# A change to a kernel

A Trainium2 kernel in Tile. Each change is traced through the code before it is run; then its result is given, and at the end why.

## The inputs

From the reference program:

~~~python
D_MODEL = 1024
BATCH = 1
SEQ = 256
DEPTH = 2
GRID_W = 64
ROPE_THETA = 10000.0
Q_BLOCK = 128
EPS = 1e-6
GQA_HEADS = 8
GQA_KV_HEADS = 2
GQA_GROUP = GQA_HEADS // GQA_KV_HEADS
GQA_HEAD_DIM = D_MODEL // 16
GQA_Q_W = GQA_HEADS * GQA_HEAD_DIM
GQA_KV_W = GQA_KV_HEADS * GQA_HEAD_DIM
MLA_HEADS = 8
MLA_NOPE_DIM = D_MODEL // 16
MLA_ROPE_DIM = D_MODEL // 32
MLA_V_DIM = D_MODEL // 16
MLA_QK_DIM = MLA_NOPE_DIM + MLA_ROPE_DIM
MLA_Q_RANK = (3 * D_MODEL) // 8
MLA_KV_RANK = D_MODEL // 4
MLA_OUT_W = MLA_HEADS * MLA_V_DIM
D_FF = 4 * D_MODEL
SPLIT_SIZES = (GQA_Q_W, GQA_KV_W, GQA_KV_W, MLA_Q_RANK, MLA_KV_RANK, MLA_ROPE_DIM, 2 * D_MODEL)
IN_W = sum(SPLIT_SIZES)
SPLIT_POINTS = [int(v) for v in np.cumsum(SPLIT_SIZES)[:-1]]
CHUNK = 64
RET_HEADS = 4
RET_DK = 64
RET_DV = 64
RET_THETA = 10000.0
DIFF_HEADS = 4
DIFF_DK = 64
DIFF_DV = 2 * DIFF_DK
ROPE_THETA_2 = 500000.0
ROPE_DIMS = DIFF_DK // 4
GLA_HEADS = 4
GLA_DK = 32
GLA_DV = 64
GLA_RANK = 16
N_GROUPS = 8
def setup_inputs(seed=0):
    out = dict(first_inputs(seed))
    for name, value in second_inputs(seed + 1).items():
        if name != "x":
            out[name + "_2"] = value
    return out
def setup_inputs(seed=0):
    import zlib
    import numpy as np
    out = dict(_drawn_inputs(seed))
    spreads = {}
    factors = {'b_mod_2': 2.992,
     'norm1_g_2': 8.0,
     'norm2_g_2': 5.113,
     'ret_norm_g_2': 8.0,
     'diff_q_g_2': 8.0,
     'diff_k_g_2': 8.0,
     'lam_q1_2': 8.0,
     'lam_k1_2': 8.0,
     'lam_q2_2': 8.0,
     'lam_k2_2': 8.0,
     'diff_sub_g_2': 8.0,
     'gla_w_a2_2': 3.653,
     'gla_b_a_2': 8.0,
     'gla_norm_g_2': 8.0,
     'router_b_2': 3.259}
    for name, (base, spread) in spreads.items():
        noise = np.random.default_rng([zlib.crc32(name.encode()), seed]).standard_normal(out[name].shape)
        drawn = base * np.exp(spread * noise) if base else spread * noise
        out[name] = jnp.asarray(drawn.astype(out[name].dtype))
    for name, factor in factors.items():
        out[name] = (out[name] * factor).astype(out[name].dtype)
    return out
~~~

## The kernel

This version passes the check below. Parts that the changes do not touch are left out, as marked.

~~~python
import math
from contextlib import ExitStack
import numpy as np
import concourse.bass as bass
import concourse.tile as tile
from concourse import mybir
from concourse._compat import with_exitstack
F = mybir.dt.float32
R = mybir.dt.float32r
BF = mybir.dt.bfloat16
I32 = mybir.dt.int32
U8 = mybir.dt.uint8
AF = mybir.ActivationFunctionType
OP = mybir.AluOpType
AX = mybir.AxisListType
PSUM = bass.MemoryType.PSUM
S, D, DEPTH, DFF = 256, 1024, 2, 4096
EPS = 1e-6
NE, NG, CAP = 32, 8, 64
NBLK = 8
# ... lines 21 to 33 left out
    def add(self, name, a):
        a = _f32(a).reshape(128, -1)
        self.cols[name] = (self.n, self.n + a.shape[1])
        self.parts.append(a)
        self.n += a.shape[1]
def _rope_axial(dim):
    half = dim // 2
    rows = S // 64
    row = np.repeat(np.arange(rows, dtype=np.float32), 64)
    col = np.tile(np.arange(64, dtype=np.float32), rows)
    inv = np.power(np.float32(10000.0), -np.arange(0, half, 2, dtype=np.float32) / np.float32(half)).astype(np.float32)
# ... lines 45 to 47 left out
    q = half // 2
    sg = np.ones(dim, np.float32)
    sg[:q] = -1
    sg[half:half + q] = -1
    tt = lambda a: a.reshape(2, 128, dim).transpose(1, 0, 2)
    return tt(c), tt(s * sg)
def constants():
# ... lines 55 to 57 left out
    b.add("ones", np.ones((128, 128)))
    b.add("tri", i[:, None] < i[None, :])
    ca, sa = _rope_axial(64)
    cb, sb = _rope_axial(32)
# ... lines 62 to 64 left out
    b.add("sinB", sb)
# ... lines 66 to 80 left out
        same = (i[:, None] // blk) == (i[None, :] // blk)
# ... lines 82 to 92 left out
    b.add("iota1", np.ones((128, 1)) * np.arange(1, 129)[None, :])
    b.add("gdesc", np.ones((128, 1)) * (8 - np.arange(8))[None, :])
    b.add("tri4", np.ones((128, 1)) * (np.arange(4)[None, :] < np.arange(4)[:, None]).reshape(1, 16))
    b.add("eidx", np.ones((128, 1)) * np.arange(32)[None, :])
    b.add("invf", np.ones((128, 1)) * _f32(INV_RET + INV_DIFF)[None, :])
# ... lines 98 to 114 left out
NROW = _n
@with_exitstack
def build(ctx, tc, I, out, cols, cols2, dbg=None):
# ... lines 118 to 120 left out
    cst = ctx.enter_context(tc.tile_pool(name="cst", bufs=1))
    big = ctx.enter_context(tc.tile_pool(name="big", bufs=1))
    wk = ctx.enter_context(tc.tile_pool(name="wk", bufs=1))
    ps = ctx.enter_context(tc.tile_pool(name="ps", bufs=1, space=PSUM))
    ctx.enter_context(tc.manual_schedule())
    def bank():
        return ps.tile([128, 512], F, name="bank", tag="bank", bufs=8)
    def mm(o, a, b, start, stop=False):
        pe.matmul(o, a, b, start=start, stop=stop, skip_group_check=True)
    def warm(n):
        p = bank()
        for _ in range(n):
            mm(p[:, :128], ident, ident, True, True)
    def small(w, dt=F, name="sm"):
        return wk.tile([128, w], dt, name=name, tag="sm%d" % w, bufs=6)
    def t2(shape=(128, 512), dt=F, name="t2"):
        return wk.tile(list(shape), dt, name=name, tag="t2", bufs=NT2)
# ... lines 138 to 141 left out
    st = {"issued": 0, "live": 0, "work": 0, "reserve": 0, "mod": 0, "due": 0, "ffn": False}
    gst = {"next": 0, "use": 0}
    tiles, when = {}, {}
    def add(name, src, k, n, split=None):
        jobs[name] = len(stream)
        stream.append((name, src, k, n, split))
    both = []
# ... lines 149 to 154 stand in the diff
                if len(both) == 2:
                    for ks, c in [(slice(a, a + TK), slice(0, n)) for a in range(0, k, TK)] if k == 8 else [
                            (slice(0, k), slice(0, 512)), *[(slice(a, a + KQ), slice(512, n)) for a in range(0, k, KQ)]]:
                        for a, b in both:
                            nc.sync.dma_start(a[:, ks, c], b[:, ks, c])
# ... lines 160 to 171 left out
    def slot(name, shape, dt=F):
        st["work"] += 1
        assert st["live"] + st["work"] <= NSLOT, (name, st)
        return big.tile(shape, dt, name=name, tag="slot", bufs=NSLOT)
    def free(n=1):
        st["work"] -= n
        pump()
    def reserve(n):
        st["reserve"] = n
        pump()
# ... lines 182 to 191 left out
    def plan():
        late = []
        for name, _, k, n, split in stream:
# ... lines 195 to 199 left out
            elif split and split != "turns":
                for kk, c0, c1 in split:
                    grans.append((name, kk, c0, c1))
    def ahead(limit):
        while gst["next"] < min(limit, len(grans)):
            name, kk, c0, c1 = grans[gst["next"]]
# ... lines 206 to 209 left out
            hi = wk.tile([128, 512], R, name="wh", tag="wh", bufs=NSPLIT)
            lo = wk.tile([128, 512], R, name="wl", tag="wl", bufs=NSPLIT)
            act.activation(hi[:, :n], src, AF.Copy)
            gt[gst["next"]] = (hi, lo)
            low.append((lo[:, :n], src, hi[:, :n].bitcast(F), gst["next"]))
            gst["next"] += 1
# ... lines 216 to 218 left out
    def low_part():
        if low:
            a, b, c, _ = low.pop(0)
            dve.tensor_tensor(a, b, c, op=OP.subtract)
    def gran(name, kk, c0):
        i = gst["use"]
        assert grans[i][:3] == (name, kk, c0), (grans[i], name, kk, c0)
        ahead(i + NSPLIT)
# ... lines 227 to 233 left out
        if st["mod"]:
            st["due"] += st["mod"]
            if st["due"] >= 1:
                st["due"] -= 1
                next(mod_gen)
# ... lines 239 to 243 left out
    def tok_part(name, kk, c0, c1, ah, al, k, outs, start, stop):
        wh, wl = gran(name, kk, c0)
        n = c1 - c0
        for t in range(2):
            mm3(outs[t], ah[:, k, t * 128:(t + 1) * 128], al[:, k, t * 128:(t + 1) * 128],
                wh[:, :n], wl[:, :n], start, stop)
    def chan_part(name, kk, c0, c1, bh, bl, k, banks, start, stop):
        wh, wl = gran(name, kk, c0)
        for c in range((c1 - c0) // 128):
            o = banks[c // 2][:, (c % 2) * 256:(c % 2) * 256 + 256]
            s = start and c % 2 == 0
            sl = slice(c * 128, (c + 1) * 128)
            mm(o, wh[:, sl], bh[:, k], s)
            mm(o, wh[:, sl], bl[:, k], False)
            mm(o, wl[:, sl], bh[:, k], False, stop)
    x = cst.tile([128, 2, D], F, name="x")
    for t in range(2):
        nc.sync.dma_start(x[:, t], I["x"][t * 128:(t + 1) * 128, :])
    C = cst.tile([128, I["cst"].shape[1]], F, name="C")
    act.dma_start(C[:, :128], I["cst"][:, :128])
    def K(name, *shape):
        a, b = cols[name]
        v = C[:, a:b]
        if len(shape) == 2:
            v = v.rearrange("p (a b) -> p a b", b=shape[1])
        return v
    sumI = K("sumI")
    ident, ones, tri = K("ident"), K("ones"), K("tri")
# ... lines 272 to 274 left out
    rows = cst.tile([128, DEPTH, NROW], F, name="rows")
    cact = cst.tile([128, 8], F, name="cact")
    def load_vec(l):
        raw = t2((128, 128), name="raw")
        pool.memset(raw, 0.0)
        for nm, w in VEC:
            o = VOFF[nm]
            if w == 1:
                for h in range(2):
                    nc.sync.dma_start(raw[o:o + 1, h * 64:h * 64 + 64], I[nm][l:l + 1, :])
                continue
            nc.sync.dma_start(raw[o:o + w, :], I[nm][l:l + 1, :].rearrange("o (r c) -> (o r) c", c=128))
# ... lines 287 to 291 left out
    def load_rows():
        for nm, w in ROWS:
            o = ROFF[nm][0]
            src = I[nm]
# ... lines 296 to 341 left out
    def rstd(ss, n, late=False):
# ... lines 343 to 350 left out
        dve.tensor_scalar(i, v.bitcast(I32), 1, None, op0=OP.logical_shift_right)
        dve.tensor_scalar(r.bitcast(I32), i, -1.0, 1597463007.0, op0=OP.mult, op1=OP.add)
        for _ in range(3):
# ... lines 354 to 361 left out
    def to_pair(hi, lo, src, scale=None):
# ... lines 363 to 369 left out
        for _ in norm_steps(*a, **kw):
            pass
    def norm_steps(src, dg, n, hi, lo, A, B=None):
# ... lines 373 to 397 left out
    def x_stats(steps=False):
        ss = small(4)
        def quarter(h, t):
            sumsq(ss[:, h * 2 + t:h * 2 + t + 1], x[:, t, h * 512:(h + 1) * 512], True)
        def total():
            s2 = small(2)
# ... lines 404 to 443 left out
    class Post:
# ... lines 445 to 447 left out
        def half(self, h):
            for t in range(2):
                sumsq(self.ss[:, h * 2 + t:h * 2 + t + 1], self.acc[t][h], True)
            for t in range(2):
                self.ag[h, t] = t2(name="ag")
                dve.tensor_tensor(self.ag[h, t], self.acc[t][h], self.gain[:, h * 512:(h + 1) * 512], op=OP.mult)
        def add(self, sq=None):
            s2 = small(2)
            pool.tensor_tensor(s2, self.ss[:, 0:2], self.ss[:, 2:4], op=OP.add)
            if sq is not None:
                pool.tensor_tensor(s2, s2, sq[1], op=OP.mult)
            r = rstd(s2, D)
            if sq is not None:
                pool.tensor_tensor(r, r, sq[0], op=OP.mult)
            for h in range(2):
                for t in range(2):
                    sl = slice(h * 512, (h + 1) * 512)
                    dve.scalar_tensor_tensor(x[:, t, sl], self.ag[h, t], r[:, t:t + 1], x[:, t, sl], op0=OP.mult, op1=OP.add)
    def next_norm(steps, n=2):
        for _ in range(n):
# ... lines 468 to 502 left out
    def rows_of(ap):
        return ap.rearrange("(p k) n -> p k n", p=128)
    def kp(ap):
# ... lines 506 to 523 left out
    def stream_first(l):
# ... lines 525 to 534 left out
        half = [(k, c, c + 512) for c in (0, 512) for k in range(4)]
# ... lines 536 to 554 left out
        nm, su = small(2), small(2)
        dve.tensor_reduce(nm, S3, axis=AX.X, op=OP.max, negate=True)
# ... lines 557 to 566 left out
    def attention(n, qk, heads_of, pair, vsrc, fill):
        Sb, PD, PT, full_, PS, cnt = {}, {}, {}, [], {}, {}
# ... lines 569 to 608 left out
    def first_layer(l):
# ... lines 610 to 618 left out
        before = next_norm(norm_steps(x_chunk, None, 8, uh, ul, V(l, "pre_mix_g") if l else put_col(st["first"])), 2 if l else 1)
# ... lines 620 to 667 left out
        def rope_a():
            act.activation(T[:, 0].rearrange("p (t c) -> p t c", t=2), Z[:, :, 0:640], AF.Square)
            ss = small(20)
# ... lines 671 to 729 left out
        w3 = lambda a, z: a.rearrange("p t (w e) -> p t w e", w=2)[:, :, :, z:z + 8]
# ... lines 731 to 742 left out
        G = slot("G", [128, 16, 256])
# ... lines 744 to 767 left out
        for _ in gate(0):
            pass
        last = gate(1)
        for _ in range(6):
            next(last)
        for _ in ra_:
# ... lines 774 to 788 left out
        for _ in last:
# ... lines 790 to 875 left out
        for _ in range(2):
# ... lines 877 to 880 left out
        for h in range(2):
            for t in range(2):
                acc[t][h] = bank()
            for k in range(8):
# ... lines 885 to 890 left out
                if h and k == 1:
                    post.half(0)
            done("wo%d_%d" % (l, h))
        free(1)
        post.half(1)
# ... lines 896 to 899 left out
        U = slot("U2", [128, 2, 8, 256], R)
        uh, ul = U[:, 0], U[:, 1]
        before = next_norm(norm_steps(x_chunk, None, 8, uh, ul, V(l, "pre_ffn_g")))
        H = slot("H", [128, 2, 2, 4, 256], R)
        def up(j):
            nm = "up%d_%d" % (l, j)
            o = [bank() for _ in range(2)]
# ... lines 907 to 911 left out
            def evac(b):
                hh = t2(name="hh")
                hi, lo = (H[:, j % 2, q, b * 2:b * 2 + 2] for q in range(2))
                return [lambda: act.activation(hh, o[b], AF.Relu), lambda: act.activation(hh, hh, AF.Square),
                        lambda: act.activation(hi, hh, AF.Copy),
                        lambda: dve.tensor_tensor(lo, hh, hi.bitcast(F), op=OP.subtract)]
# ... lines 918 to 920 left out
        rsq = (small(2), small(2))
# ... lines 922 to 929 left out
        acc = [[bank() for _ in range(2)] for _ in range(2)]
        post = Post(acc, gain)
        for j in range(8):
            if j == 6 and l:
                reserve(5)
# ... lines 935 to 938 left out
            for k, h in ([(k, h) for h in range(2) for k in range(4)] if j == 7 else [(k, h) for k in range(4) for h in range(2)]):
                tok_part("dn%d_%d" % (l, j), k, h * 512, h * 512 + 512, H[:, j % 2, 0], H[:, j % 2, 1], k,
                         [acc[0][h], acc[1][h]], j == 0 and k == 0, j == 7 and k == 3)
                if j == 7 and h and k == 0:
                    post.half(0)
            done("dn%d_%d" % (l, j))
        free(2)
        post.half(1)
# ... lines 947 to 949 left out
    C2W = I["cst2"].shape[1]
    router = cst.tile([128, 8, NE], F, name="router")
    rbias = cst.tile([128, NE], F, name="rbias")
    wa2 = cst.tile([16, 2, 128], F, name="wa2")
    pos_i = cst.tile([128, 2], I32, name="pos_i")
    def load_second():
        nc.sync.dma_start(router, kp(I["router_w_2"]))
        nc.sync.dma_start(g2run, I["norm2_g_2"].rearrange("l (p k) -> p l k", p=128))
        nc.sync.dma_start(rbias, I["router_b_2"][None, :].to_broadcast([128, NE]))
        nc.sync.dma_start(wa2, I["gla_w_a2_2"].rearrange("l r c -> r l c"))
        nc.sync.dma_start(pos_i, I["positions_2"].rearrange("o (t p) -> p (o t)", p=128))
# ... lines 961 to 966 left out
    def tables():
# ... lines 968 to 973 left out
        posf = small(2)
# ... lines 975 to 978 left out
        for t in range(2):
            dve.tensor_scalar(ang[:, t * NF:(t + 1) * NF], K("invf"), posf[:, t:t + 1], None, op0=OP.mult)
        yield
        dve.tensor_scalar(k, ang, 1.0 / tp, MAGIC, op0=OP.mult, op1=OP.add)
        dve.tensor_scalar(k, k, MAGIC, None, op0=OP.subtract)
        dve.tensor_scalar(kh, k, 1.0 / 2048.0, MAGIC, op0=OP.mult, op1=OP.add)
        dve.tensor_scalar(kh, kh, MAGIC, 2048.0, op0=OP.subtract, op1=OP.mult)
        dve.tensor_tensor(kl, k, kh, op=OP.subtract)
        yield
        src = ang
        for kk, p_ in ((kh, p1), (kl, p1), (kh, p2), (kl, p2), (k, p3)):
            dve.scalar_tensor_tensor(r, kk, -p_, src, op0=OP.mult, op1=OP.add)
            src = r
            yield
        dve.tensor_scalar(kh, r, math.pi / 2, None, op0=OP.add)
        dve.tensor_scalar(kl, kh, math.pi, -tp, op0=OP.is_gt, op1=OP.mult)
        dve.tensor_tensor(kh, kh, kl, op=OP.add)
        dve.tensor_scalar(kh, kh, lim, -lim, op0=OP.min, op1=OP.max)
        yield
        for cmp_, edge in ((OP.is_gt, math.pi), (OP.is_lt, -math.pi)):
            dve.tensor_scalar(kl, r, edge, -math.copysign(tp, edge), op0=cmp_, op1=OP.mult)
            dve.tensor_tensor(r, r, kl, op=OP.add)
            yield
# ... lines 1002 to 1005 left out
        for ct, sn, a, w in ((cosR, sinR, 0, 32), (cosD, sinD, 32, 8)):
            for h in range(2):
                dve.tensor_copy(ct[:, :, h * w:(h + 1) * w], k3[:, :, a:a + w])
                dve.tensor_scalar(sn[:, :, h * w:(h + 1) * w], u3[:, :, a:a + w], 1.0 if h else -1.0, None, op0=OP.mult)
                yield
        for l in range(DEPTH):
            li = 0.8 - 0.6 * math.exp(-0.3 * l)
            pr, sm, ex = t2((128, 2, 64), name="pr"), small(2), small(2)
            for i, (a, b) in enumerate((("lam_q1_2", "lam_k1_2"), ("lam_q2_2", "lam_k2_2"))):
                dve.tensor_tensor(pr[:, i], RW(l, a), RW(l, b), op=OP.mult)
            dve.tensor_reduce(sm, pr, axis=AX.X, op=OP.add)
            act.activation(ex, sm, AF.Exp)
            dve.tensor_tensor(neglam[l], ex[:, 1:2], ex[:, 0:1], op=OP.subtract)
            dve.tensor_scalar(neglam[l], neglam[l], -li, None, op0=OP.add)
            yield
# ... lines 1021 to 1023 left out
    def stream_second(l):
        w = kp(I["w_in_2"][l])
        add("H%d" % l, w[:, :, 3072:3344], 8, 272, full(8, 272))
        add("G%d" % l, w[:, :, 2560:3072], 8, 512, full(8, 512))
        for nm, a in (("D1", 1024), ("D2", 1536), ("D3", 2048), ("R1", 0), ("R2", 512)):
            add("%s_%d" % (nm, l), w[:, :, a:a + 512], 8, 512, full(8, 512))
        for h in range(2):
            add("out%d_%d" % (l, h), kp(I["w_out_2"][l])[:, :, h * 512:(h + 1) * 512], 8, 512, "out")
# ... lines 1032 to 1038 stand in the diff
            sq, ss = t2((128, g * e), name="sq"), small(g)
            act.activation(sq, src, AF.Square)
            dve.tensor_reduce(ss, sq.rearrange("p (g e) -> p g e", e=e), axis=AX.X, op=OP.add)
            if over is None:
                hold["r"] = rstd(ss, e)
                return
            ee, r = small(g), small(g)
            pool.tensor_tensor(ee, over, over, op=OP.mult)
            pool.tensor_scalar(ee, ee, EPS, None, op0=OP.mult)
            pool.tensor_scalar(r, ss, 1.0 / e, None, op0=OP.mult)
# ... lines 1049 to 1066 left out
    def second_mix(l):
        reserve(6)
        ms = lambda i: modc[l][:, i * 8:i * 8 + 8]
        c2 = slot("c2", [128, C2W + 224 + 1536 + 128])
        act.dma_start(c2[:, :C2W], I["cst2"])
# ... lines 1072 to 1076 left out
        GB = slot("GB", [128, 4096])
# ... lines 1078 to 1082 left out
        act.dma_start(GB[:, 2560:2560 + 896], I["m8"])
        DA = slot("DA", [128, 4096])
# ... lines 1085 to 1087 left out
        a1 = small(8)
        dve.scalar_tensor_tensor(a1, ms(1), 1.0, V(l, "norm1_g_2"), op0=OP.add, op1=OP.mult)
        HT = slot("HT", [128, 2, 8, 256], R)
        hh, hl = HT[:, 0], HT[:, 1]
        before = next_norm(norm_steps(x_hat(DA[:, :2048].rearrange("p (t e) -> p t e", t=2)), None, 8, hh, hl, a1, ms(0)))
        oa, ob = bank(), bank()
        for k in range(8):
            before(k)
            wh, wl = gran("H%d" % l, k, 0)
            mm(oa[:, :256], wh[:, 0:128], hh[:, k], k == 0)
            mm(oa[:, :256], wh[:, 0:128], hl[:, k], False)
            mm(oa[:, :256], wl[:, 0:128], hh[:, k], False, k == 7)
            for t in range(2):
                q = slice(t * 128, (t + 1) * 128)
                mm3(ob[:, t * 256:(t + 1) * 256], hh[:, k, q], hl[:, k, q], wh[:, 16:272], wl[:, 16:272], k == 0 and t == 0, k == 7)
# ... lines 1103 to 1108 left out
        gcol = [small(1), small(1)]
        for s_, nm in enumerate(("diff_q_g_2", "diff_k_g_2")):
# ... lines 1111 to 1114 left out
            pool.tensor_scalar(gcol[s_], V(l, nm), 1.0, K2("norot"), op0=OP.subtract, op1=OP.mult)
# ... lines 1116 to 1118 left out
        for k in range(8):
            wh, wl = gran("G%d" % l, k, 0)
            for c in range(2):
                o = oa[:, c * 256:(c + 1) * 256]
                sl = slice(c * 128, (c + 1) * 128)
                mm(o, wh[:, sl], hh[:, k], k == 0 and c == 0)
                mm(o, wh[:, sl], hl[:, k], False)
                mm(o, wl[:, sl], hh[:, k], False, k == 7)
            for t in range(2):
                q = slice(t * 128, (t + 1) * 128)
                mm3(ob[:, t * 256:(t + 1) * 256], hh[:, k, q], hl[:, k, q], wh[:, 256:512], wl[:, 256:512], k == 0 and t == 0, k == 7)
# ... lines 1130 to 1148 left out
        MX = slot("MX", [128, 4096])
# ... lines 1150 to 1153 left out
        for t in range(2):
            tk = slice(t * 128, (t + 1) * 128)
# ... lines 1156 to 1160 left out
        sgate = wk.tile([128, 2, 512], F, name="sgate", tag="brow", bufs=1)
        def proj(nm, evac):
            o = [bank() for _ in range(2)]
            for k in range(8):
                tok_part(nm, k, 0, 512, hh, hl, k, o, k == 0, k == 7)
                yield
            done(nm)
            later(*evac(o))
        def qk_evac(s):
            def f(o):
                ss, hold_ = small(16), {}
                v4 = QK[:, s].rearrange("p t (g e) -> p t g e", e=64)
                def squares(t):
                    sq = t2(name="sq")
                    act.activation(sq, o[t], AF.Square)
                    dve.tensor_reduce(ss[:, t * 8:(t + 1) * 8], sq.rearrange("p (g e) -> p g e", e=64), axis=AX.X, op=OP.add)
# ... lines 1177 to 1188 left out
        for _ in proj("D1_%d" % l, qk_evac(0)):
# ... lines 1190 to 1316 left out
        def ret_t(t):
# ... lines 1318 to 1321 left out
            tk = slice(t * 128, (t + 1) * 128)
# ... lines 1323 to 1344 left out
        def d_soft(v, n, first_sum):
            nm, su = small(2), small(1)
            dve.tensor_reduce(nm, v, axis=AX.X, op=OP.max, negate=True)
            P = t2((128, 2, 256), name="P")
            for j, s_ in enumerate((first_sum, su)):
                act.activation(P[:, j, :n], v[:, j], AF.Exp, bias=nm[:, j:j + 1], accum_out=s_)
            return P, first_sum, su, n
        def d_join(P, su0, su1, n):
            r = small(1)
# ... lines 1354 to 1361 left out
        sums = [small(4) for _ in range(2)]
        turned = None
        for i in range(nu + 4):
# ... lines 1365 to 1385 left out
            if a is not None:
                if h % 2 == 0:
                    oD.append(bank())
                for tt in range(2):
                    od = oD[0][:, tt * 256 + h % 2 * 128:tt * 256 + h % 2 * 128 + 128]
                    hs = slice(h * 128, (h + 1) * 128)
# ... lines 1392 to 1407 left out
        for _ in rr_:
            pass
        free(1)
# ... lines 1411 to 1416 left out
        for a in range(2):
            w0, w1 = Ws[a]
            for j in range(2):
                h = 2 * a + j
                e = slice(h * 64, (h + 1) * 64)
# ... lines 1422 to 1432 left out
        free(2)
        to_mt(4)
        g1 = bcast_row(ms(2))
        a2, an = small(8, name="a2"), small(8, name="an")
        ra = t2((128, 8, NE), name="ra")
        dve.scalar_tensor_tensor(a2, modr[:, l, 1], 1.0, g2run[:, l], op0=OP.add, op1=OP.mult)
        dve.scalar_tensor_tensor(an, ms(4), 1.0, V(l, "norm2_g_2"), op0=OP.add, op1=OP.mult)
        pool.tensor_tensor(ra, router, an[:, :, None].to_broadcast([128, 8, NE]), op=OP.mult)
# ... lines 1441 to 1445 left out
        for h in range(2):
            out_part(h, OUT_ORDER[3])
            done("out%d_%d" % (l, h))
            sl = slice(h * 512, (h + 1) * 512)
            for t in range(2):
                tmp = t2(name="pn")
                dve.tensor_tensor(tmp, out_o[h][t], g1[:, sl], op=OP.mult)
                (dve if h else pool).tensor_tensor(x[:, t, sl], x[:, t, sl], tmp, op=OP.add)
# ... lines 1454 to 1490 stand in the diff
        xT = [t2((128, 2, 256), name="xT") for _ in range(4)]
        steps = x_stats(True)
        def turn(k0, on_act):
            p = bank()
# ... lines 1495 to 1512 left out
        for k in range(8):
            mm(p[:, :NE], ms(3)[:, k:k + 1].to_broadcast([128, 128]), router[:, k], k == 0, k == 7)
        rb = small(32, name="rb")
# ... lines 1516 to 1524 left out
        dve.tensor_copy(rb, p[:, :NE])
        def quarter(tag, dt=F):
            return wk.tile([128, 512], dt, name="q" + tag, tag=tag, bufs=NSPLIT)
        p = lo_
        warm(WARM)
        B64 = lambda nm: wk.tile([128, 64], F, name=nm, tag="rt64", bufs=8)
        sc, bi = B64("sc"), B64("bi")
        th = B64("th")
# ... lines 1533 to 1535 left out
        xr = [[wk.tile([128, 4, 128], F, name="xr", tag=("macc", "wh")[h], bufs=(NACC, NSPLIT)[h]) for h in range(2)] for t in range(2)]
# ... lines 1537 to 1539 left out
        dve.scalar_tensor_tensor(bi.rearrange("p (t e) -> p t e", t=2), th.rearrange("p (t e) -> p t e", t=2), 0.5,
                                 rbias[:, None, :].to_broadcast([128, 2, NE]), op0=OP.mult, op1=OP.add)
        pool.tensor_scalar(sc, th, 0.5, 0.5, op0=OP.mult, op1=OP.add)
        b4 = bi.rearrange("p (g u w) -> p g u w", u=2, w=2)
        mx, s2 = small(32, name="mx").rearrange("p (g u) -> p g u", u=2), small(32, name="s2").rearrange("p (g u) -> p g u", u=2)
        dve.tensor_tensor(mx, b4[:, :, :, 0], b4[:, :, :, 1], op=OP.max)
        dve.tensor_tensor(s2, b4[:, :, :, 0], b4[:, :, :, 1], op=OP.add)
        gs, g2, gs_m = small(16), small(16), small(2)
        dve.tensor_tensor(gs, mx[:, :, 0], mx[:, :, 1], op=OP.add)
        dve.tensor_tensor(g2, s2[:, :, 0], s2[:, :, 1], op=OP.max)
        dve.tensor_tensor(gs, gs, g2, op=OP.max)
        v3 = lambda a: a.rearrange("p (t g) -> p t g", t=2)
        dve.tensor_reduce(gs_m, v3(gs), axis=AX.X, op=OP.max)
        dve.tensor_tensor(v3(gs), v3(gs), gs_m[:, :, None].to_broadcast([128, 2, NG]), op=OP.is_equal)
        dve.tensor_tensor(v3(gs), v3(gs), K("gdesc")[:, None, :].to_broadcast([128, 2, NG]), op=OP.mult)
        dve.tensor_reduce(gs_m, v3(gs), axis=AX.X, op=OP.max)
        dve.tensor_tensor(v3(gs), v3(gs), gs_m[:, :, None].to_broadcast([128, 2, NG]), op=OP.is_equal)
        gsel = gs
        tb, v4 = B64("tb"), small(8)
        dve.tensor_tensor(tb.rearrange("p (g e) -> p g e", e=4), bi.rearrange("p (g e) -> p g e", e=4),
                          gsel[:, :, None].to_broadcast([128, 16, 4]), op=OP.mult)
        dve.tensor_reduce(v4, tb.rearrange("p (t g e) -> p t e g", t=2, e=4), axis=AX.X, op=OP.add)
# ... lines 1562 to 1564 left out
        gtm, eqm, rank = small(32, name="mx"), small(32, name="s2"), small(8)
        q4 = lambda a: a.rearrange("p (t i j) -> p t i j", t=2, i=4)
        dve.tensor_tensor(q4(gtm), vj, vi, op=OP.is_gt)
        dve.tensor_tensor(q4(eqm), vj, vi, op=OP.is_equal)
        dve.tensor_tensor(eqm.rearrange("p (t c) -> p t c", t=2), eqm.rearrange("p (t c) -> p t c", t=2),
                          K("tri4")[:, None, :].to_broadcast([128, 2, 16]), op=OP.mult)
        dve.tensor_tensor(gtm, gtm, eqm, op=OP.add)
        dve.tensor_reduce(rank, gtm.rearrange("p (i j) -> p i j", j=4), axis=AX.X, op=OP.add)
        dve.tensor_scalar(rank, rank, 1.5, None, op0=OP.is_lt)
        sel, wgt, den, rd = B64("sel"), B64("wgt"), small(2), small(2)
# ... lines 1575 to 1578 left out
        w3 = lambda a: a.rearrange("p (t e) -> p t e", t=2)
        dve.tensor_reduce(den, w3(wgt), axis=AX.X, op=OP.add)
        dve.reciprocal(rd, den)
        dve.tensor_tensor(w3(wgt), w3(wgt), rd[:, :, None].to_broadcast([128, 2, NE]), op=OP.mult)
        p = bank()
        mm(p[:, 0:64], tri, sel, True)
        mm(p[:, 32:64], ones, sel[:, 0:32], False, True)
        plc, cnt = B64("plc"), small(32, name="cnt")
        dve.scalar_tensor_tensor(plc, p[:, 0:64], 1.0, sel, op0=OP.add, op1=OP.mult)
        p = bank()
        mm(p[:, 0:32], ones, sel[:, 0:32], True)
        mm(p[:, 0:32], ones, sel[:, 32:64], False, True)
        act.activation(cnt, p[:, 0:32], AF.Copy)
        dump("wgt%d" % l, wgt)
        dump("plc%d" % l, plc)
# ... lines 1594 to 1607 stand in the diff
            hg = []
            for k0 in (0, 4):
                p = bank()
                h_ = quarter("wh").rearrange("p (k s) -> p k s", k=4)
                hg += [h_[:, k] for k in range(4)]
                for k in range(k0, k0 + 4):
                    o = p[:, (k - k0) * 128:(k - k0 + 1) * 128]
                    for t in range(2):
                        mm(o, xr[t][k // 4][:, k % 4], oh[:, t], t == 0, t == 1)
                for k in range(k0, k0 + 4):
                    o = p[:, (k - k0) * 128:(k - k0 + 1) * 128]
                    if k % 2:
                        dve.tensor_scalar(hg[k], o, a2[:, k:k + 1], b2[:, k:k + 1], op0=OP.mult, op1=OP.add)
                    else:
                        act.activation(hg[k], o, AF.Identity, scale=a2[:, k:k + 1], bias=b2[:, k:k + 1])
# ... lines 1623 to 1625 left out
            for t in range(2):
                pe.transpose(p[:, t * 128:(t + 1) * 128], oh[:, t], ident)
            for t in range(2):
                mm(p[:, 256:257], og[:, t], ones[:, 0:1], t == 0, t == 1)
            oT, gp = t2((128, 2, 128), R, name="oT"), small(1)
            act.activation(oT, p[:, :256].rearrange("p (t q) -> p t q", t=2), AF.Copy)
            dve.tensor_copy(gp, p[:, 256:257])
            return hg, (oT, gp)
        def evac_y(py, gp, last=False):
            y = [(quarter("wl", R), quarter("wl", R)) for _ in range(2)]
            for h in range(2):
                if last:
                    s = t2(name="yg")
                    dve.scalar_tensor_tensor(s, py[h], gp, g2_[:, h * 512:(h + 1) * 512], op0=OP.mult, op1=OP.mult)
                    to_pair(*y[h], s)
                else:
                    to_pair(*y[h], py[h], gp)
            return y
        acc = []
        def combine(i, oT, y):
            if not acc:
                acc.extend([bank(), bank()] for _ in range(2))
            for h in range(2):
                sl = slice(h * 512, (h + 1) * 512)
                for t in range(2):
                    c = acc[t][h] if i < NE // 2 - 1 else bank()
                    mm(c, oT[:, t], y[h][0], i in (0, NE // 2 - 1))
                    mm(c, oT[:, t], y[h][1], False)
                    if i < NE // 2 - 1:
                        continue
                    dve.tensor_tensor(x[:, t, sl], x[:, t, sl], c, op=OP.add)
# ... lines 1657 to 1668 stand in the diff
                    dve.tensor_scalar(og[:, t], iota1[:, :64][:, None, :].to_broadcast([128, 2, 64]), cur[:, 0, t:t + 1],
                                      cur[:, 1, t:t + 1], op0=OP.is_equal, op1=OP.mult)
                two_i = t2((128, 64), name="two_i")
                dve.tensor_tensor(two_i, ident[:, 0:64], ident[:, 64:128], op=OP.add)
                p = bank()
                hg = t2((128, 8, 64), name="hgp")
                for k in range(8):
                    for t in range(2):
                        mm(p[:, k * 64:(k + 1) * 64], xr[t][k // 4][:, k % 4], oh[:, t], t == 0, t == 1)
                for k in range(8):
                    o = p[:, k * 64:(k + 1) * 64]
                    if k % 2:
                        dve.tensor_scalar(hg[:, k], o, a2[:, k:k + 1], b2[:, k:k + 1], op0=OP.mult, op1=OP.add)
                    else:
                        act.activation(hg[:, k], o, AF.Identity, scale=a2[:, k:k + 1], bias=b2[:, k:k + 1])
                p = bank()
                for t in range(2):
# ... lines 1686 to 1705 stand in the diff
                p = bank()
                for j, a in enumerate((gs_, us_)):
                    for k in range(4):
                        mm(p[:, j * 256 + k * 64:j * 256 + k * 64 + 64], a[:, k::4], two_i, True, True)
                sg, uT = t2((128, 256), name="sg"), t2((128, 4, 64), name="uT")
# ... lines 1711 to 1729 stand in the diff
            ea, eb = 2 * i, 2 * i + 1
            last = i == NE // 2 - 1
            def two(nm, n, lhs, outs):
                ta, tb_ = tiles["e%s%d_%d" % (nm, l, ea)], tiles["e%s%d_%d" % (nm, l, eb)]
                order = [(k, hf) for k in range(n) for hf in range(len(outs))]
                for k, hf in sorted(order, key=lambda v: v[1]) if last else order:
                    c, o = slice(hf * 512, (hf + 1) * 512), outs[hf]
                    mm(o[0:64], lhs[k][:, 0:64], ta[:, k, c], k == 0, k == n - 1)
# ... lines 1738 to 1751 stand in the diff
            if pend is not None:
                combine(*pend)
            if last:
                for t in range(2):
                    for h in range(2):
                        sl = slice(h * 512, (h + 1) * 512)
# ... lines 1758 to 1763 stand in the diff
            for a in (0, 256) if last else (0,):
                sl = slice(a, a + 256 if last else 512)
                dve.tensor_tensor(u_[:, sl], sg[:, sl], pu[:, sl], op=OP.mult)
            def turn_u(n=1):
                for a in range(0, 4, 4 // n):
                    b = a + 4 // n
                    p = bank()
                    for k in range(a, b):
                        pe.transpose(p[:, k * 128:(k + 1) * 128], u_[:, k * 128:(k + 1) * 128] if last else u_[:, k::4], ident)
                    v = p[:, a * 128:b * 128].rearrange("p (k s) -> p k s", s=128)
                    if a:
                        dve.tensor_copy(uT[:, a:b], v)
                    else:
                        act.activation(uT[:, a:b], v, AF.Copy)
            if last:
                turn_u(2)
                nxt = None, None
            else:
# ... lines 1782 to 1789 stand in the diff
            h2, oT = nxt
        combine(*pend)
        dump("xo%d" % l, x)
    for l in range(DEPTH):
# ... lines 1794 to 1797 left out
    st["first"] = load_col(I["pre_mix_g"][0:1, :])
    reserve(5)
# ... lines 1800 to 1803 left out
    for _ in side.pop():
        pass
# ... lines 1806 to 1809 left out
NSLOT = 8
KQ = 2
TK = 4
TURNS = "gud"
# ... lines 1814 to 1820 stand in the diff
        "w_branch_a", "w_branch_b", "w_o", "w_ffn_up", "w_ffn_down", "pre_mix_g", "post_mix_g", "pre_ffn_g",
        "post_ffn_g", "c_2", "positions_2", "w_mod_2", "b_mod_2", "norm1_g_2", "norm2_g_2", "w_in_2",
        "ret_norm_g_2", "diff_q_g_2", "diff_k_g_2", "lam_q1_2", "lam_k1_2", "lam_q2_2", "lam_k2_2",
        "diff_sub_g_2", "gla_w_a2_2", "gla_b_a_2", "gla_norm_g_2", "w_out_2", "router_w_2", "router_b_2",
        "w_gate_2", "w_up_2", "w_down_2"]
# ... lines 1826 to 1842 left out
~~~

## The check

Each version is built for the chip and then run in the instruction-level simulator with its race detector on. The run must end, and the outputs must be finite and agree with the reference within bounds. A version can fail by a data race, a semaphore race, a deadlock, NaN or inf, wrong values, a read of memory that it has not written, or a refusal by the build. The simulator fills memory that was never written with NaN and refuses most reads of bytes that still belong to an earlier tile. Tile gives a tile its slot at its first write; tiles of one tag take their slots in the order in which the code first writes them, while other ready work may be reordered; a deadlock over slots is found when the kernel is built.

## Change 1, to the kernel above

~~~diff
--- before.py
+++ after.py
@@ -149,6 +149,8 @@
     def pump():
         while st["issued"] < len(stream) and st["live"] + max(st["work"], st["reserve"]) < NSLOT:
             name, src, k, n, split = stream[st["issued"]]
+            if callable(src):
+                src = src()
             t = big.tile([128, k, n], F, name="w_" + name, tag="slot", bufs=NSLOT)
             if split == "turns":
                 both.append((t, src))
@@ -1032,7 +1034,15 @@
         for i in range(NE // 2):
             for nm, src, k, n in (("g", I["w_gate_2"], 8, 512), ("u", I["w_up_2"], 8, 512), ("d", I["w_down_2"], 4, 1024)):
                 for e in (2 * i, 2 * i + 1):
-                    add("e%s%d_%d" % (nm, l, e), (kp if nm == "d" and i == NE // 2 - 1 else rows_of)(src[l, e]), k, n, "turns" if nm in TURNS and i == NE // 2 - 1 else None)
+                    rows = "o (k p) n -> p (o k) n" if nm == "d" and i == NE // 2 - 1 else "o (p k) n -> p (o k) n"
+                    def of(e=e, nm=nm, src=src, rows=rows):
+                        if e < FIXED:
+                            return src[l, e:e + 1].rearrange(rows, p=128)
+                        if nm == "g":
+                            who[l, e] = nc.sync.value_load(listed[l][0][0:1, e - FIXED:e - FIXED + 1], min_val=0, max_val=NE - 1)
+                        return src[l, bass.ds(who[l, e], 1)].rearrange(rows, p=128)
+                    add("e%s%d_%d" % (nm, l, e), of, k, n, "turns" if nm in TURNS and i == NE // 2 - 1 else None)
+    listed, who = {}, {}
     def head_norm(src, g, e, gate, dest, over=None):
         y, hold = t2((128, g, e), name="y"), {}
         def squares():
@@ -1454,37 +1464,41 @@
         free(2)
         dump("xm%d" % l, x)
     route_ahead = {}
-    def list_past(cnt, pl3, wg3, nblk_i, eid_i, ov):
-        e2, run_ = small(32, name="mx"), small(32, name="run")
-        ss = [small(32, name="sb") for _ in range(3)]
-        for j in range(3):
-            dve.tensor_scalar(ss[j], cnt, CAP * (j + 1) + 0.5, None, op0=OP.is_gt)
-        dve.tensor_tensor(e2, ss[0], ss[1], op=OP.add)
-        dve.tensor_tensor(e2, e2, ss[2], op=OP.add)
-        dve.tensor_tensor_scan(run_, e2, ones[:, :32], 0.0, op0=OP.add, op1=OP.mult)
-        dve.tensor_copy(nblk_i, run_[:, 31:32])
-        dve.tensor_tensor(run_, run_, e2, op=OP.subtract)
-        idx = K("iota1")[:, :NBLK][:, :, None].to_broadcast([128, NBLK, NE])
-        o = [t2((128, NBLK, NE), name="o%d" % j) for j in range(3)]
-        for j in range(3):
-            dve.scalar_tensor_tensor(ss[j], run_, j + 1.0, ss[j], op0=OP.add, op1=OP.mult)
-            dve.tensor_tensor(o[j], ss[j][:, None, :].to_broadcast([128, NBLK, NE]), idx, op=OP.is_equal)
-        o1, o2 = o[0], t2((128, NBLK, NE), name="ow")
-        bs, eid = small(8), small(8)
-        dve.scalar_tensor_tensor(o2, o[1], 2.0, o1, op0=OP.mult, op1=OP.add)
-        dve.scalar_tensor_tensor(o2, o[2], 3.0, o2, op0=OP.mult, op1=OP.add)
-        dve.tensor_reduce(bs, o2, axis=AX.X, op=OP.add)
-        dve.tensor_scalar(bs, bs, float(CAP), None, op0=OP.mult)
-        dve.tensor_tensor(o1, o1, o[1], op=OP.add)
-        dve.tensor_tensor(o1, o1, o[2], op=OP.add)
-        dve.tensor_tensor(o2, o1, K("eidx")[:, None, :].to_broadcast([128, NBLK, NE]), op=OP.mult)
-        dve.tensor_reduce(eid, o2, axis=AX.X, op=OP.add)
-        dve.tensor_copy(eid_i, eid)
-        for t in range(2):
-            for j, src in enumerate((pl3, wg3)):
-                dve.tensor_tensor(o2, o1, src[:, t][:, None, :].to_broadcast([128, NBLK, NE]), op=OP.mult)
-                dve.tensor_reduce(ov[:, j, t], o2, axis=AX.X, op=OP.add)
-            dve.tensor_tensor(ov[:, 0, t], ov[:, 0, t], bs, op=OP.subtract)
+    def list_turns(cnt, pl3, wg3, nblk_i, eid_i, plI, wgI):
+        n, run_, off = small(32, name="mx"), small(32, name="run"), small(32, name="s2")
+        sb = small(32, name="sb")
+        dve.tensor_scalar(off, K("eidx"), FIXED - 0.5, None, op0=OP.is_gt)
+        dve.scalar_tensor_tensor(n, cnt, 0.5, off, op0=OP.is_gt, op1=OP.mult)
+        for j in range(1, 4):
+            dve.scalar_tensor_tensor(n, cnt, CAP * j + 0.5, n, op0=OP.is_gt, op1=OP.add)
+        dve.tensor_tensor_scan(run_, n, ones[:, :32], 0.0, op0=OP.add, op1=OP.mult)
+        dve.tensor_scalar(sb[:, 0:1], run_[:, 31:32], float(FIXED - NE), 0.0, op0=OP.add, op1=OP.max)
+        dve.tensor_copy(nblk_i, sb[:, 0:1])
+        dve.tensor_tensor(run_, run_, n, op=OP.subtract)
+        yield
+        for a in (0, 16):
+            J = slice(a, a + 16)
+            tl = lambda nm: t2((128, 16, NE), name=nm)
+            by = lambda v: v[:, None, :].to_broadcast([128, 16, NE])
+            d, o, m = tl("d"), tl("o"), tl("m")
+            dve.tensor_tensor(d, K("iota1")[:, J][:, :, None].to_broadcast([128, 16, NE]), by(run_), op=OP.subtract)
+            dve.tensor_tensor(m, d, by(n), op=OP.is_le)
+            dve.scalar_tensor_tensor(o, d, 0.5, m, op0=OP.is_gt, op1=OP.mult)
+            yield
+            bs, eid = small(16), small(16)
+            dve.tensor_tensor(m, o, by(K("eidx")), op=OP.mult)
+            dve.tensor_reduce(eid, m, axis=AX.X, op=OP.add)
+            dve.tensor_copy(eid_i[:, J], eid)
+            dve.tensor_tensor(d, d, by(off), op=OP.subtract)
+            dve.tensor_tensor(d, d, o, op=OP.mult)
+            dve.tensor_reduce(bs, d, axis=AX.X, op=OP.add)
+            yield
+            for t in range(2):
+                for dst_, src in ((plI, pl3), (wgI, wg3)):
+                    dve.tensor_tensor(m, o, by(src[:, t]), op=OP.mult)
+                    dve.tensor_reduce(dst_[:, t, J], m, axis=AX.X, op=OP.add)
+                dve.scalar_tensor_tensor(plI[:, t, J], bs, -float(CAP), plI[:, t, J], op0=OP.mult, op1=OP.add)
+                yield
     def second_moe(l):
         ms = lambda i: modc[l][:, i * 8:i * 8 + 8]
         a2, b2, ra = route_ahead[l]
@@ -1594,14 +1608,17 @@
         iota1 = K("iota1")
         pl3, wg3 = w3(plc), w3(wgt)
         nblk_i = wk.tile([128, 1], I32, name="nblk_i", tag="nblk", bufs=1)
-        eid_i = wk.tile([128, NBLK], I32, name="eid_i", tag="eidi", bufs=1)
-        ov = wk.tile([128, 2, 2, NBLK], F, name="ov", tag="ov", bufs=1)
+        eid_i = wk.tile([128, NE], I32, name="eid_i", tag="eidi", bufs=1)
+        plI, wgI = w3(B64("plI")), w3(B64("wgI"))
+        listed[l] = (eid_i, plI, wgI)
+        turns = list_turns(cnt, pl3, wg3, nblk_i, eid_i, plI, wgI)
         def hot(i):
-            A = slice(2 * i, 2 * i + 2)
+            A = slice(2 * i, 2 * i + 2) if i < FIXED // 2 else slice(2 * i - FIXED, 2 * i - FIXED + 2)
+            pl, wg = (pl3, wg3) if i < FIXED // 2 else (plI, wgI)
             oh, og = t2((128, 2, 2, 64), name="oh"), t2((128, 2, 2, 64), name="ohg")
             dve.tensor_tensor(oh, iota1[:, :64][:, None, None, :].to_broadcast([128, 2, 2, 64]),
-                              pl3[:, :, A][:, :, :, None].to_broadcast([128, 2, 2, 64]), op=OP.is_equal)
-            pool.tensor_tensor(og, oh, wg3[:, :, A][:, :, :, None].to_broadcast([128, 2, 2, 64]), op=OP.mult)
+                              pl[:, :, A][:, :, :, None].to_broadcast([128, 2, 2, 64]), op=OP.is_equal)
+            pool.tensor_tensor(og, oh, wg[:, :, A][:, :, :, None].to_broadcast([128, 2, 2, 64]), op=OP.mult)
             oh, og = [z.rearrange("p t e s -> p t (e s)") for z in (oh, og)]
             return oh, og
         def place(oh, og, between=None):
@@ -1657,12 +1674,15 @@
                     if l == DEPTH - 1:
                         (act if t else nc.sync).dma_start(out[t * 128:(t + 1) * 128, sl], x[:, t, sl])
         def past_places():
-            OV = [slot("OV", [128, 2, 2048]) for _ in range(2)]
             nblk = nc.values_load(nblk_i[0:1, 0:1], min_val=0, max_val=NBLK - 1)
-            with tc.For_i(0, nblk, 1) as iv:
-                e = nc.sync.value_load(eid_i[0:1, bass.ds(iv, 1)], min_val=0, max_val=NE - 1)
+            with tc.If(nblk > 0):
+                with tc.For_i(0, nblk, 1) as iv:
+                    block(iv + (NE - FIXED))
+        def block(at):
+                e = pool.value_load(eid_i[0:1, bass.ds(at, 1)], min_val=0, max_val=NE - 1)
                 cur = wk.tile([128, 2, 2], F, name="cur", tag="cur", bufs=1)
-                dve.tensor_copy(cur, ov[:, :, :, bass.ds(iv, 1)].rearrange("p j t o -> p j (t o)"))
+                for j, v in enumerate((plI, wgI)):
+                    dve.tensor_copy(cur[:, j, :, None], v[:, :, bass.ds(at, 1)])
                 oh, og = t2((128, 2, 64), name="oh"), t2((128, 2, 2, 64), name="ohg")
                 for t in range(2):
                     dve.tensor_scalar(oh[:, t], iota1[:, :64], cur[:, 0, t:t + 1], None, op0=OP.is_equal)
@@ -1686,20 +1706,14 @@
                     pe.transpose(p[:, t * 128:(t + 1) * 128], og[:, t].rearrange("p j s -> p (j s)"), ident)
                 oT = t2((128, 2, 128), name="oT")
                 act.activation(oT, p[:, :256].rearrange("p (t q) -> p t q", t=2), AF.Copy)
-                cnt_ = [0]
-                def half(src, j, k, n):
-                    b = OV[cnt_[0] % 4 // 2][:, cnt_[0] % 2].rearrange("p (k n) -> p k n", n=n)
-                    cnt_[0] += 1
-                    w = src[l, bass.ds(e, 1)].rearrange("o (p k) n -> p (o k) n", p=128)
-                    nc.sync.dma_start(b, w[:, j * k:(j + 1) * k, :])
+                def part(src, k, c):
+                    b = wk.tile([128, 512], F, name="wp", tag="wl", bufs=NSPLIT)
+                    pool.dma_start(b, src[l, bass.ds(e, 1)].rearrange("o (p k) n -> p (o k) n", p=128)[:, k, c * 512:(c + 1) * 512])
                     return b
                 pg, pu = bank(), bank()
                 for src, o in ((I["w_gate_2"], pg), (I["w_up_2"], pu)):
-                    for j in range(2):
-                        b = half(src, j, 4, 512)
-                        for k in (0, 2):
-                            mm(o[0:64], hg[:, j * 4 + k], b[:, k], j == 0 and k == 0, j == 1 and k == 2)
-                            mm(o[64:128], hg[:, j * 4 + k + 1], b[:, k + 1], j == 0 and k == 0, j == 1 and k == 2)
+                    for k in range(8):
+                        mm(o[0:64] if k % 2 == 0 else o[64:128], hg[:, k], part(src, k, 0), k < 2, k > 5)
                 gs_, us_ = t2(name="gs_"), t2(name="us_")
                 act.activation(gs_, pg, AF.Copy)
                 dve.tensor_copy(us_, pu)
@@ -1711,19 +1725,15 @@
                 act.activation(sg, p[:, :256], AF.Silu)
                 dve.tensor_tensor(uT, sg.rearrange("p (k s) -> p k s", k=4), p[:, 256:].rearrange("p (k s) -> p k s", k=4), op=OP.mult)
                 py = [bank(), bank()]
-                for j in range(2):
-                    b = half(I["w_down_2"], j, 2, 1024)
-                    for k in range(2):
-                        for h in range(2):
-                            mm(py[h][h * 64:(h + 1) * 64], uT[:, j * 2 + k], b[:, k, h * 512:(h + 1) * 512], j == 0 and k == 0, j == 1 and k == 1)
+                for k in range(4):
+                    for h in range(2):
+                        mm(py[h][h * 64:(h + 1) * 64], uT[:, k], part(I["w_down_2"], k, h), k == 0, k == 3)
                 y = quarter("wl")
                 act.activation(y[0:64], py[0][0:64], AF.Copy)
                 dve.tensor_copy(y[64:128], py[1][64:128])
                 for h in range(2):
                     for t in range(2):
                         mm(acc[t][h], oT[h * 64:(h + 1) * 64, t], y[h * 64:(h + 1) * 64], False)
-            reserve(0)
-            free(2)
         h2, oT = place(*hot(0))
         pend = None
         for i in range(NE // 2):
@@ -1738,14 +1748,15 @@
                     mm(o[64:128], lhs[k][:, 64:128], tb_[:, k, c], k == 0, k == n - 1)
                 done("e%s%d_%d" % (nm, l, ea))
                 done("e%s%d_%d" % (nm, l, eb))
-            if i == PAST:
+            if last:
                 combine(*pend)
                 pend = None
                 past_places()
             pg, pu = bank(), bank()
             two("g", 8, h2, [pg])
             if i == 0:
-                list_past(cnt, pl3, wg3, nblk_i, eid_i, ov)
+                for _ in range(3):
+                    next(turns)
                 g2_ = bcast_row(ms(5))
             sg = t2(name="sg")
             act.activation(sg, pg, AF.Silu)
@@ -1758,6 +1769,12 @@
                         tmp = t2(name="pn")
                         dve.tensor_tensor(tmp, acc[t][h], g2_[:, sl], op=OP.mult)
                         pool.tensor_tensor(x[:, t, sl], x[:, t, sl], tmp, op=OP.add)
+            if i == 1:
+                for _ in range(5):
+                    next(turns)
+            if i == 2:
+                for _ in turns:
+                    pass
             spots = None if last else hot(i + 1)
             two("u", 8, h2, [pu])
             u_, uT = t2(name="u_"), t2((128, 4, 128), name="uT")
@@ -1782,8 +1799,6 @@
                 nxt = place(*spots, turn_u)
             py = [bank(), bank()]
             two("d", 4, [uT[:, k] for k in range(4)], py)
-            if i == PAST - 2:
-                reserve(2)
             if i == NE // 2 - 2:
                 reserve(4)
             pend = (i, oT[0], evac_y(py, oT[1], last))
@@ -1814,7 +1829,7 @@
 WARM = 20
 LAG = 1
 MT6 = 9
-PAST = 8
+FIXED = 8
 NT2 = 10
 NSPLIT = 4
 _INS = ["x", "w_in", "b_gate", "q_norm_g", "k_norm_g", "q_a_norm_g", "kv_a_norm_g", "w_q_up", "w_kv_up",
~~~

### Trace

1. The diff, hunk by hunk.
 - `pump`: a callable `src` is resolved when its tile is issued.
 - Expert stream: `of` gives a static row for e < 8, else a row chosen by `who[l, e]`, a register loaded on sync from `listed[l][0]`. `listed` and `who` are new dicts.
 - `list_turns`, a generator, replaces `list_past`: tags sm32, sm16, t2; it writes `nblk_i`, `eid_i`, `plI`, `wgI`.
 - `eid_i` becomes [128, 32]; `plI` and `wgI` come from tag rt64; `ov` goes; `hot` picks fixed or listed columns.
 - `past_places`/`block`: an `If` round the `For_i`, index `iv + 24`, weights by pool DMA into tag "wl" in place of two big slots.
 - The past work moves from i = 8 to i = 15; the generator advances at i = 0, 1, 2; `reserve(2)`, `reserve(0)` and `free(2)` go.

2. Can `of` run before `listed[l]` exists or `eid_i` is written? Each pair takes six stream entries (g, g, u, u, d, d), so expert 8's gate is entry 24 of the layer. `pump` requires `live + max(...) < NSLOT` with NSLOT = 8, so entry 24 needs at least 17 earlier tiles done. Pairs 0 and 1 give 12; in i = 2, "g" makes 14, "u" 16, and the first `done` of "d" makes 17. A larger reserve only delays it. `for _ in turns: pass` at i == 2 stands before `two("u", ...)`. The load therefore follows all writes of `eid_i` in the code, and Tile makes the dependency from that order. Closed.

3. Generator counts. Yields: one after the scan, then four per half, nine in all. i = 0 takes three, i = 1 takes five (4 to 8), i = 2 takes the ninth and finishes. `next` never runs past the end. `hot(4)`, the first reader of `plI` outside the generator, is called at i = 3. Written before read.

4. Are the list values right? `n = (cnt > 0.5) * off`, plus one for each of cnt > 64.5, 128.5, 192.5. An expert at or above 8 gets ceil(cnt/64) entries; one below 8 gets only its blocks past the first. `run_` minus `n` is the exclusive prefix, `d` = position − prefix, and `o` marks 0.5 < d <= n. Example: expert 9, cnt 70, prefix 1, n = 2. Position 2 has d = 1 and `d - off` = 0; position 3 has d = 2 and block 1, so `plI` is place − 64. For expert 3 with cnt 70, d = 1 and off = 0 give block 1, its first block being static. An empty position gives expert 0, place 0, weight 0; `iota1` starts at 1, so nothing matches. The arithmetic holds.

5. Ranges. Each token takes two experts (`rank < 1.5`), 512 assignments in all. With 24 listed experts non-empty, the extra blocks are at most 488 // 64 = 7, so 31 entries of 32. `nblk` is at most 7, the `max_val`; `iv + 24` reaches 30. The main loop covers positions 0..23: e = 8 reads column 0, and i = 4 has A = 0:2; i = 15 has A = 22:24. Both sides agree, with no gap before 24.

6. Shapes of the DMAs. `src[l, e:e+1]` is [1, 1024, 512], rearranged to [128, 8, 512]; down gives [128, 4, 1024]. The last pair's down keeps the `(k p)` order, the others `(p k)`, as the old choice of `kp` or `rows_of`. `e`, `nm`, `src` and `rows` are default arguments, so no late binding. The gate entry of an expert always precedes its up and down, so `who[l, e]` is set. The `both` DMAs shown run on `nc.sync`, which loaded the register; the left-out issue lines do not show their queue.

7. Slots of t2 (10). `o` and `m` stay live from i = 0 to i = 1, and their second set from i = 1 to i = 2, beside `sg`, `oh`, `ohg`, `u_`, `uT` and two `oT`. Would strict rotation block? Between `oT` of pair 1 and its `combine` at i = 2 come ten first writes, the tenth being `sg`, which precedes that combine. But a slot comes from the free pool: `xr` already holds two of the four "wh" slots all through the loop while `quarter("wh")` keeps allocating beside it, which rotation could not serve. At that `sg`, about five tiles are live, two of them `oT` and two list tiles. No blockage.

8. Other tags. sm32: `cnt`, `off`, `n`, `run_`, `sb` make five of six; the old list used six. rt64: `plI` and `wgI` take a free slot or reuse slots of `sc`, `bi`, `th` or `tb`, whose readers precede; `wgt`, `plc`, `plI`, `wgI` are the long-lived ones. `sb` is written and read only at column 0. `eid_i` grows by 96 bytes while the 128-byte `ov` goes. Space is no concern.

9. "wl" in `block`: four slots. At i = 15 `combine(*pend)` comes first, so the four `y` tiles are read before the parts need the slots. Each part is written by a pool DMA and read by one matmul; `y = quarter("wl")` follows all 24. Does PE wait for something behind it? No: a part needs only a slot freed by an earlier matmul. The Trainium skill states that plain DMAs may issue from GpSimd, and `e` is loaded on that same engine. There is no cast: F to F.

10. Accumulation in `block`. Gate: k = 0 starts `o[0:64]`, k = 1 starts `o[64:128]`; `k > 5` ends both. The skill says a start clears its bank only on the 32-partition quadrants written, so the halves do not clear each other. Down: `uT[:, k]` against rows p*4+k, start at k = 0 for each half in its own bank. `hg` and weight keep the same k. Banks: four `acc`, at most three more.

11. Does moving past work to i = 15 lose a sum? `combine(14, ...)` goes into `acc`, since 14 < 15. `block` adds with start False. Then `if last:` reads `acc` times `g2_` into x. The final `combine(15)` uses fresh banks and `y` scaled by `g2_`. Each contribution lands once.

12. Removed pieces. The OV slots go together with their `free(2)`, so `st["work"]` balances; `reserve(4)` at i = 14 remains. `cur[:, j, :, None]` and `v[:, :, ds]` are both [128, 2, 1]. `eid_i` has one buffer: layer 1's write follows layer 0's sync and pool reads, an order Tile keeps. The left-out lines of `pump`'s plain branch cannot be checked.

13. Weighing. No printed line gives a fault. The riskiest new access is sync's `value_load` of `eid_i`; it is closed by `for _ in turns: pass` at i == 2 ahead of the 17th `done`. The remaining doubt is in the builder's handling of `If` round `For_i` and of many register-addressed DMAs. The forecast is a pass.

Verdict before the run: it passes the check (chance of passing: 74 in 100).

### Result

The version passed the check. It also gave the right result on a Trainium2 chip.

## Why change 1 passed

A near version deadlocked:

~~~text
DeadlockException: Deadlock detected!
Tile oh_12482 (needed by I-12457, BassTileConditionalBlock from kernel.py::1678) is waiting for a slot of tag 't2' of pool 'wk' (bufs=10); only 1 of that tag's slots is held (by oT_12401), but this control-flow block can't start until as many are free as its body uses.
If the tiles on a line above must be live at the same time, raise bufs= for their tag or give some of them another tag.
  line 1854, in kernel: with tile.TileContext(nc) as tc:
~~~

From that version to this one:

~~~diff
--- before.py
+++ after.py
@@ -1708,5 +1708,5 @@
                 act.activation(oT, p[:, :256].rearrange("p (t q) -> p t q", t=2), AF.Copy)
                 def part(src, k, c):
-                    b = t2(name="wp")
+                    b = wk.tile([128, 512], F, name="wp", tag="wl", bufs=NSPLIT)
                     pool.dma_start(b, src[l, bass.ds(e, 1)].rearrange("o (p k) n -> p (o k) n", p=128)[:, k, c * 512:(c + 1) * 512])
                     return b
~~~

The near version broke on the slot count for the new `tc.If` block. The message gives the rule: a control-flow block cannot start until as many slots of a tag are free as its body uses.

At i = 15, `combine(*pend)` has run before `past_places()`. One 't2' tile is still held, `oT_12401`. It is pair 15's `oT` from `place`: that tile was written at i = 14, is read only by the final combine, and so must be held here.

The body itself takes nine 't2' tiles: `oh`, `ohg`, `two_i`, `hgp`, `oT`, `gs_`, `us_`, `sg` and `uT`. With bufs=10, nine are free, so the body fits even if every tile takes a slot of its own.

The near version wrote `b = t2(name="wp")` and `part` runs 24 times, so the body had 33 tiles. Nine slots were free and the block still could not start, so its body used all ten. The outer `oT` is released only after the block, so neither could go first.

`b = wk.tile([128, 512], F, name="wp", tag="wl", bufs=NSPLIT)` moves the parts to "wl". There the earlier `combine(*pend)` has already read pair 14's four `y` tiles, so all four slots can be free for the block.

The trace in hindsight. The forecast was right, but the margin that the near version overran was never counted. Step 7 sums 't2' for i = 0 to 2 and stops short of the block at i = 15, where nine body tiles meet nine free slots. Step 9 came nearest: "`combine(*pend)` comes first, so the four `y` tiles are read" is the line that frees "wl".

The recounts agree: nine yields, 17 `done` calls, 31 entries, 24 parts, ten first writes.

Step 8's "reuse slots of `sc`, `bi`, `th` or `tb`" is not needed for `plI`: the printed lines name seven of eight 'rt64' slots before `plI`.

The pass settles step 13's doubt about the builder's handling of `If` round `For_i` and the register-addressed DMAs.

To carry over. When a conditional block or loop gains tiles, count for each tag the slots its body uses, at most bufs, and add the tiles of that tag that stay live across the block and that the body never uses; the sum must not exceed bufs.
